# A change to a kernel

A Trainium2 kernel in Tile for eight cores. Each change is traced through the code before it is run; then its result is given, and at the end why.

## The inputs

From the reference program:

~~~python
D_MODEL = 1024
BATCH = 1
SEQ = 1024
DEPTH = 2
GRID_W = 64
CTX_LEN = 256
HEAD_DIM = 64
N_HEADS_TOTAL = D_MODEL // HEAD_DIM
A_HEADS = N_HEADS_TOTAL // 2
A_KV_HEADS = A_HEADS // 4
A_REP = A_HEADS // A_KV_HEADS
B_HEADS = N_HEADS_TOTAL // 4
C_HEADS = N_HEADS_TOTAL // 4
DIFF_DIM = HEAD_DIM // 2
WIN_H_MAX = 8
WIN_W = 16
Q_BLOCK = 128
FFN_DIM = ((8 * D_MODEL // 3 + 127) // 128) * 128
ROPE_THETA = 10000.0
EPS = 1e-6
IN_SIZES = (A_HEADS * HEAD_DIM, A_KV_HEADS * HEAD_DIM, A_KV_HEADS * HEAD_DIM,
            B_HEADS * HEAD_DIM, B_HEADS * HEAD_DIM, B_HEADS * HEAD_DIM,
            C_HEADS * HEAD_DIM, C_HEADS * HEAD_DIM, C_HEADS * HEAD_DIM)
IN_COLS = A_HEADS * HEAD_DIM + 2 * A_KV_HEADS * HEAD_DIM + 3 * B_HEADS * HEAD_DIM + 3 * C_HEADS * HEAD_DIM
kernel_name = "hybrid_gqa_natten_diffattn_convffn_prefix"
_drawn_inputs = setup_float32
def setup_float32(seed: int = 0) -> dict:
    key = jax.random.key(0)
    ks = jax.random.split(key, 26)
    D = D_MODEL
    def nrm(k, shape, s):
        return jax.random.normal(k, shape, jnp.float32) * s
    return {
        "x": nrm(ks[0], (BATCH, SEQ, D), 1.0),
        "c": nrm(ks[1], (BATCH, D), 1.0),
        "ctx": nrm(ks[2], (BATCH, CTX_LEN, D), 1.0),
        "c_ctx": nrm(ks[3], (D,), 1.0),
        "w_ada": nrm(ks[4], (DEPTH, D, 6 * D), 0.5 * D ** -0.5),
        "b_ada": nrm(ks[5], (DEPTH, 6 * D), 0.01),
        "g_norm1": 1.0 + nrm(ks[6], (DEPTH, D), 0.01),
        "w_in": nrm(ks[7], (DEPTH, D, IN_COLS), D ** -0.5),
        "gq_a": 1.0 + nrm(ks[8], (DEPTH, HEAD_DIM), 0.01),
        "gk_a": 1.0 + nrm(ks[9], (DEPTH, HEAD_DIM), 0.01),
        "gq_b": 1.0 + nrm(ks[10], (DEPTH, HEAD_DIM), 0.01),
        "gk_b": 1.0 + nrm(ks[11], (DEPTH, HEAD_DIM), 0.01),
        "rpb_b": nrm(ks[12], (DEPTH, B_HEADS, 2 * WIN_H_MAX - 1, 2 * WIN_W - 1), 0.02),
        "gq_c": 1.0 + nrm(ks[13], (DEPTH, DIFF_DIM), 0.01),
        "gk_c": 1.0 + nrm(ks[14], (DEPTH, DIFF_DIM), 0.01),
        "lambda_q1": nrm(ks[15], (DEPTH, DIFF_DIM), 0.1),
        "lambda_k1": nrm(ks[16], (DEPTH, DIFF_DIM), 0.1),
        "lambda_q2": nrm(ks[17], (DEPTH, DIFF_DIM), 0.1),
        "lambda_k2": nrm(ks[18], (DEPTH, DIFF_DIM), 0.1),
        "g_subln": 1.0 + nrm(ks[19], (DEPTH, 2 * DIFF_DIM), 0.01),
        "w_out": nrm(ks[20], (DEPTH, D, D), D ** -0.5),
        "g_norm2": 1.0 + nrm(ks[21], (DEPTH, D), 0.01),
        "w_up": nrm(ks[22], (DEPTH, D, 2 * FFN_DIM), D ** -0.5),
        "conv_w": nrm(ks[23], (DEPTH, 3, 2 * FFN_DIM), 3 ** -0.5),
        "conv_b": nrm(ks[24], (DEPTH, 2 * FFN_DIM), 0.01),
        "w_down": nrm(ks[25], (DEPTH, FFN_DIM, D), FFN_DIM ** -0.5),
    }
def setup_float32(seed=0):
    import zlib
    import numpy as np
    out = dict(_drawn_inputs(seed))
    spreads = {}
    factors = {'b_ada': 3.761,
     'g_norm1': 8.0,
     'gq_a': 8.0,
     'gk_a': 8.0,
     'gq_b': 8.0,
     'gk_b': 8.0,
     'rpb_b': 30.382,
     'gq_c': 8.0,
     'gk_c': 8.0,
     'lambda_q1': 8.0,
     'lambda_k1': 8.0,
     'lambda_q2': 8.0,
     'lambda_k2': 8.0,
     'g_subln': 42.158,
     'g_norm2': 8.0,
     'conv_b': 8.0}
    for name, (base, spread) in spreads.items():
        noise = np.random.default_rng([zlib.crc32(name.encode()), seed]).standard_normal(out[name].shape)
        drawn = base * np.exp(spread * noise) if base else spread * noise
        out[name] = __import__('jax').numpy.asarray(drawn.astype(out[name].dtype))
    for name, factor in factors.items():
        out[name] = (out[name] * factor).astype(out[name].dtype)
    return out
def setup_inputs():
    return {k: jnp.asarray(v).astype(jnp.bfloat16) for k, v in setup_float32(0).items()}
~~~

## The kernel

This version passes the check below. Parts that the changes do not touch are left out, as marked.

~~~python
import math
import numpy as np
import concourse.bass as bass
from concourse import mybir
BF = mybir.dt.bfloat16
F16 = mybir.dt.float16
F32 = mybir.dt.float32
ACTF = mybir.ActivationFunctionType
ALU = mybir.AluOpType
AX = mybir.AxisListType
ET = mybir.EngineType
GRP = [list(range(8))]
ALL = ("core_a", "core_b", "hbm")
EPS = 1e-6
P = 128
NT = 160
# ... lines 17 to 43 left out
def _mask_table():
    m = np.full((8, 128, 640), -1e30, np.float32)
    for p in range(8):
        r0 = 2 * _win_start(p)
        for q in range(128):
            r, c = 2 * p + q // 64, q % 64
            rs = min(max(r - 4, 0), 8)
            cs = min(max(c - 8, 0), 48)
# ... lines 52 to 59 left out
def kernel(tc, ins, outs):
    nc = tc.nc
    V, S, G, T = nc.vector, nc.scalar, nc.gpsimd, nc.tensor
# ... lines 63 to 81 left out
    with ExitStack() as es:
        cp = es.enter_context(tc.sbuf_pool(name="cst", bufs=1))
        ar = es.enter_context(tc.sbuf_pool(name="ar", bufs=1))
        wk = es.enter_context(tc.sbuf_pool(name="wk", bufs=1))
        pp = es.enter_context(tc.psum_pool(name="ps", bufs=1))
        dr = es.enter_context(tc.tile_pool(name="dr", bufs=1, space=bass.MemoryType.DRAM))
# ... lines 88 to 91 left out
        def aft(a, b):
            tc.add_manual_dep(a.ins, b.ins.name, mybir.DependencyInfo(mybir.DependencyClass.Sync, mybir.DependencyReason.DATA), reason="load order")
        def mm(out, lhsT, rhs, start=True, stop=True):
            return T.matmul(out, lhsT=lhsT, rhs=rhs, start=start, stop=stop)
        def order(a, b):
            tc.add_manual_dep(a.ins, b.ins.name, mybir.DependencyInfo(mybir.DependencyClass.NoSync, mybir.DependencyReason.DATA), reason="table order")
        LNEXP = "natural_log_exp_and_others"
        last_exp = [None]
        epst = cp.tile([P, 1], F32, name="epst")
        V.memset(epst[:], EPS)
        rowA = cp.tile([28, 128], BF, name="rowA")
        rowB = cp.tile([44, 128], BF, name="rowB")
        cbft = cp.tile([P, 384], BF, name="cbft")
        c16t = cp.tile([P, 1280], F16, name="c16t")
        nc.sync.dma_start(out=rowA[0:8], in_=ins["c"][0, :].rearrange("(k f) -> k f", f=128))
# ... lines 107 to 115 stand in the diff
        cin = ar.tile([32, 1024], BF, name="cin", offset=67584)
        nc.sync.dma_start(out=cin[:], in_=ins["ctx"][0])
        nc.scalar.dma_start(out=c16t[:], in_=d_c16[:, :])
        tload = S.preload_act_table_set(LNEXP)
        for nm, r, n in (("g_norm1", 0, 16), ("g_norm2", 16, 16)):
            nc.gpsimd.dma_start(out=rowB[r:r + n], in_=ins[nm][:, :].rearrange("l (k f) -> (l k) f", f=128))
        GR = {}
        r = 32
        for nm, d in (("gq_a", 64), ("gk_a", 64), ("gq_b", 64), ("gk_b", 64), ("gq_c", 32), ("gk_c", 32)):
            GR[nm] = r
            n = 128 // d
            nc.gpsimd.dma_start(out=rowB[r:r + 2].rearrange("p (j d) -> p j d", d=d), in_=ins[nm][:, :].unsqueeze(1).to_broadcast([2, n, d]))
            r += 2
        WIN = {"ckv": (1792, 512, 0), "akv": (512, 256, 8192), "cq": (1536, 256, 12288), "bkv": (1024, 512, 16384),
               "qa": (0, 512, 24576), "bq": (768, 256, 32768)}
        def load_win(l, w, names, after=None):
            for nm in names:
                c0, n, off = WIN[nm]
                w[nm] = ar.tile([P, 8, n], BF, name="win_%s%d" % (nm, l), offset=off)
                d = nc.sync.dma_start(out=w[nm][:], in_=ins["w_in"][l, :, c0:c0 + n].rearrange("(k p) n -> p k n", p=P))
                if after is not None:
                    aft(d, after)
        win = {}
        pid = nc.sync.partition_id()
        rope = cp.tile([P, 4, NT], F32, name="rope")
        nc.sync.dma_start(out=rope[:], in_=d_rope[bass.ds(pid, 1)].rearrange("o p a t -> (o p) a t"))
        ident16 = c16t[:, 0:128]
        b64, b32 = c16t[:, 128:256], c16t[:, 256:384]
        identb, onesb, flipb = cbft[:, 0:128], cbft[:, 128:256], cbft[:, 256:384]
        def sel(i, b):
            o = 384 + i * 224 + b * 32
            return c16t[:, o:o + 96]
        ones32 = cp.tile([P, 128], F32, name="ones32")
        G.memset(ones32[:], 1.0)
        mp64 = [cp.tile([P, 4, 65], F16, name="mp64_%d" % i) for i in range(2)]
        mp96 = [cp.tile([P, 4, 97], F16, name="mp96_%d" % i) for i in range(2)]
        mpx64 = cp.tile([P, 3, 65], F16, name="mpx64")
# ... lines 153 to 171 stand in the diff
        T.transpose(tp[:, 0:28], rowA[:], identb[0:28, 0:28])
        V.tensor_copy(vecA[:], tp[:, 0:28])
        xT = cp.tile([P, 8, NT], F32, name="xT")
        for hf in range(2):
            tp = pp.tile([P, 4, 256], BF, name="tpx", tag="t", bufs=6)
            for k in range(4):
                kk = hf * 4 + k
                T.transpose(tp[:, k, 0:128], xin[:, kk * 128:(kk + 1) * 128], identb)
                T.transpose(tp[:, k, 128:160], cin[:, kk * 128:(kk + 1) * 128], identb[0:32, 0:32])
            S.copy(xT[:, hf * 4:hf * 4 + 4, :], tp[:, :, 0:160])
        sc0 = cp.tile([P, 16], F32, name="sc0")
        se = cp.tile([P, 16], F32, name="se")
        S.activation(se[:], vecA[:, 0:16], ACTF.Exp, scale=-1.0)
# ... lines 185 to 191 left out
        mods = []
        def modulation(l):
            ps = pt("psm")
            for j in range(6):
                for k in range(8):
                    mm(ps[:, j * 4:j * 4 + 4], wada[l][:, k, j * 128:(j + 1) * 128], mv[:, k, :], k == 0, k == 7)
            pm = cp.tile([P, 6, 2], F32, name="pm%d" % l)
            psv = ps[:, 0:24].rearrange("p (j s) -> p j s", s=4)
            pa = cp.tile([P, 6, 2], F32, name="pa%d" % l)
            V.tensor_tensor(pa[:], psv[:, :, 0:2], vecA[:, 16 + 6 * l:22 + 6 * l].unsqueeze(2).to_broadcast([P, 6, 2]), ALU.add)
            V.tensor_tensor(pm[:], psv[:, :, 2:4], pa[:], ALU.add)
            return pm
        def mod_bcast(l, pm):
            mod = cp.tile([P, 8, 12], F32, name="mod%d" % l)
            with tc.collective(replica_groups=GRP, shared_outs=[mod[:]], sems=1) as cc:
                inc = cc.remote_dma_broadcast_einops(mod[:], pm[:].rearrange("p j s -> p (j s)"), remote_sem=cc.sems[0], repeat="R p f -> S p R f")
                cc.wait_inc(cc.sems[0], inc, acquire=[mod[:]])
                tr = cc.triggers[-1]
# ... lines 210 to 216 stand in the diff
        T.transpose(tp[:, 0:44], rowB[:], identb[0:44, 0:44])
        V.tensor_copy(vec[:], tp[:, 0:44])
        for j, (nm, sc) in enumerate((("gq_a", 0.125), ("gk_a", 1.0), ("gq_b", 0.125), ("gk_b", 1.0), ("gq_c", 32 ** -0.5), ("gk_c", 1.0))):
# ... lines 220 to 227 stand in the diff
        nc.gpsimd.dma_start(out=lrow[0:1, 256:384], in_=ins["g_subln"][:, :].rearrange("l d -> (l d)").unsqueeze(0))
        crow = [wk.tile([P, 128], BF, name="crow%d" % i, tag="crow%d" % i) for i in range(3)]
        cwf = ins["conv_w"][:, :, :].rearrange("l a (k f) -> (l a k) f", f=128)
        cbf_ = ins["conv_b"][:, :].rearrange("l (k f) -> (l k) f", f=128)
        nc.gpsimd.dma_start(out=crow[0][:], in_=cwf[0:128])
        nc.gpsimd.dma_start(out=crow[1][:], in_=cwf[128:256])
        nc.gpsimd.dma_start(out=crow[2][0:8], in_=cwf[256:264])
        nc.gpsimd.dma_start(out=crow[2][8:96], in_=cbf_)
        mask = cp.tile([P, 640], BF, name="mask")
        d = nc.sync.dma_start(out=mask[:], in_=d_mask[bass.ds(pid, 1)].rearrange("o p t -> (o p) t"))
        aft(d, tr0)
        id32 = cp.tile([P, 128], F32, name="id32")
        nc.gpsimd.dma_start(out=id32[:], in_=d_id32[:, :])
        R = dr.tile([4232], BF, name="R")
        zrow = cp.tile([1, 256], BF, name="zrow")
# ... lines 243 to 263 left out
        def late_setup():
# ... lines 265 to 287 left out
        def new_bias(l):
            biases.append(wk.tile([P, 4, 640], BF, name="bias%d" % l, tag="bias"))
        def build_bias(l, h):
# ... lines 291 to 298 left out
        rv = (0xFE40 >> (ppid * 2)) & 3
        MAN = {ET.PE, ET.Activation, ET.DVE, ET.Pool, ET.SP}
        class Norm:
# ... lines 302 to 312 left out
            def square(self, m0, n=1):
                S.activation(self.sq[:, m0:m0 + n, :self.W], xT[:, m0:m0 + n, :self.W], ACTF.Square)
            def summed(self, m):
                mm(self.ps[:, :self.W], onesb, self.sq[:, m, :self.W], m == 0, m == 7)
            def rstd(self):
                W = self.W
# ... lines 319 to 329 left out
            def apply(self, out, ox, oc, lo=None):
                W = self.W
                t = wk.tile([P, 8, NT], F32, name="tn", tag="tn")
# ... lines 333 to 364 left out
        for l in range(2):
            last = l == 1
            W = 128 if last else NT
            li = 0.8 - 0.6 * math.exp(-0.3 * l)
            lo = l == 0
            region = tc.manual_schedule(engines=MAN)
            region.__enter__()
            if nrm is None:
                nrm = Norm(0, 1, NT)
                for m in range(0, 8, 4):
                    nrm.square(m, 4)
                for m in range(8):
                    nrm.summed(m)
                nrm.rstd()
                nrm.scales()
# ... lines 380 to 398 stand in the diff
                    for part in range(2 if uselo else 1):
# ... lines 400 to 406 stand in the diff
                    S.activation(self.sq[:, 0:n, :Wn], self.pv[:, 0:n, :Wn], ACTF.Square, scale=1.0 / 16)
                def stat(self):
                    n, Wn = self.n, self.Wn
                    self.sv = pt("ss")[:, 0:480].rearrange("p (n t) -> p n t", t=NT)
                    mm(self.sv[:, 0:n, :Wn], self.blk, self.sq[:, 0:n, :Wn])
                    rs = self.rs = wk.tile([P, 3, NT], F32, name="rsh", tag="rsh", bufs=2)
                    S.activation(rs[:, 0:n, :Wn], self.sv[:, 0:n, :Wn], ACTF.Ln, bias=epst[:])
                    S.activation(rs[:, 0:n, :Wn], rs[:, 0:n, :Wn], ACTF.Exp, scale=-0.5)
                def rope(self, j0, n, g, which):
                    Wn = self.Wn
                    qn = wk.tile([P, 3, NT], F32, name="qn", tag="qn", bufs=2)
                    V.scalar_tensor_tensor(out=qn[:, 0:n, :Wn], in0=self.pv[:, j0:j0 + n, :Wn], scalar=g, in1=self.rs[:, j0:j0 + n, :Wn], op0=ALU.mult, op1=ALU.mult)
                    shf = wk.tile([P, 3, NT], F32, name="shf", tag="shf", bufs=2)
                    V.stream_shuffle(out=shf[:, 0:n, :Wn], in_=qn[:, 0:n, :Wn], mask=[i ^ 1 for i in range(32)])
                    t2 = wk.tile([P, 3, NT], F32, name="t2", tag="t2", bufs=2)
                    G.tensor_tensor(t2[:, 0:n, :Wn], shf[:, 0:n, :Wn], rope[:, which + 1, :Wn].unsqueeze(1).to_broadcast([P, n, Wn]), ALU.mult)
                    V.tensor_tensor(qn[:, 0:n, :Wn], qn[:, 0:n, :Wn], rope[:, which, :Wn].unsqueeze(1).to_broadcast([P, n, Wn]), ALU.mult)
                    return qn, t2
                def do_A(self, j0, n, g, dest, head0, between=None):
                    Wn = self.Wn
                    qn, t2 = self.rope(j0, n, g, 0)
                    if between is not None:
                        between()
                    for par in range(2):
                        sl = slice(64 * par, 64 * par + 64)
                        V.tensor_tensor(dest[0:64, head0 + par:head0 + 2 * n:2, :Wn], qn[sl, 0:n, :Wn], t2[sl, 0:n, :Wn], ALU.add)
                def do_B(self, j0, n, g, dest, head0):
                    Wn = self.Wn
                    for par in range(2):
                        sl = slice(64 * par, 64 * par + 64)
                        V.scalar_tensor_tensor(out=dest[0:64, head0 + par:head0 + 2 * n:2, :Wn], in0=self.pv[sl, j0:j0 + n, :Wn], scalar=g[sl], in1=self.rs[sl, j0:j0 + n, :Wn], op0=ALU.mult, op1=ALU.mult)
                def do_C1(self, g):
                    Wn = self.Wn
                    qn, t2 = self.rope(0, 2, g, 2)
                    V.tensor_tensor(qn[:, 0:2, :Wn], qn[:, 0:2, :Wn], t2[:, 0:2, :Wn], ALU.add)
                    hi = self.hi = wk.tile([P, 2, NT], F16, name="chi", tag="chi", bufs=2)
                    S.copy(hi[:, :, :Wn], qn[:, 0:2, :Wn])
                    lw = self.lw = wk.tile([P, 2, NT], F16, name="clo", tag="clo", bufs=2)
                    V.tensor_tensor(lw[:, :, :Wn], qn[:, 0:2, :Wn], hi[:, :, :Wn], ALU.subtract)
                def do_C2(self, dest, hb, lb):
                    Wn = self.Wn
                    for m0, n in ((0, 3), (3, 3), (6, 2)):
                        ps = pt("psc")
                        for m in range(m0, m0 + n):
                            c0 = (m - m0) * NT
                            mm(ps[0:96, c0:c0 + Wn], sel(m % 4, hb), self.hi[:, m // 4, :Wn], True, False)
                            mm(ps[0:96, c0:c0 + Wn], sel(m % 4, lb), self.lw[:, m // 4, :Wn], False, True)
                        src = ps[0:96, 0:480].rearrange("p (n t) -> p n t", t=NT)[:, 0:n, :Wn]
                        if m0 == 3:
                            V.tensor_copy(dest[0:96, m0:m0 + n, :Wn], src)
                        else:
                            S.copy(dest[0:96, m0:m0 + n, :Wn], src)
            def vproj(vt, a, b, np_, part):
                ps = pt("pv")
                if part == 0:
                    for (w, cs, c0, n) in ((win["akv"], 128, 0, 128), (win["bkv"], 256, 128, 256)):
                        for k in range(8):
                            mm(ps[0:np_, c0:c0 + n], h16[:, k, a:b], w[:, k, cs:cs + n], k == 0, k == 7)
                    S.copy(vt[0:np_, 0:6, 0:64], ps[0:np_, 0:384].rearrange("p (n d) -> p n d", d=64))
                else:
                    for k in range(8):
# ... lines 468 to 506 stand in the diff
            def load_wu(ci):
                t = ar.tile([P, 8, 512], BF, name="wu%d_%d" % (l, ci), offset=WUOFF[ci % 4])
# ... lines 509 to 529 stand in the diff
                src = ins["w_out"][l].rearrange("(a s h f) n -> s f a h n", a=2, s=2, h=4)[s]
# ... lines 531 to 538 stand in the diff
            O16 = wk.tile([P, 8 * NT], F16, name="O16", tag="sq8")[:, 0:1024].rearrange("p (k s d) -> p k s d", k=8, s=2)
            oc = wk.tile([P, 4, 64], F32, name="oc", tag="oc")
            xA = kABx[:].rearrange("p h r t -> p h (r t)")
            xC = kCx[:].rearrange("p h r t -> p h (r t)")
            def subln(ocv, dst):
                sq = wk.tile([P, 4, 64], F32, name="sqo", tag="sqo")
                n = ocv.shape[1]
                G.tensor_tensor(sq[:, 0:n], ocv, ocv, ALU.mult)
                rr = wk.tile([P, 4], F32, name="rr", tag="rr")
                V.tensor_reduce(out=rr[:, 0:n], in_=sq[:, 0:n], axis=AX.X, op=ALU.add)
                S.activation(rr[:, 0:n], rr[:, 0:n], ACTF.Ln, scale=1.0 / 64, bias=epst[:])
                S.activation(rr[:, 0:n], rr[:, 0:n], ACTF.Exp, scale=-0.5)
                G.tensor_tensor(sq[:, 0:n], ocv, rr[:, 0:n].unsqueeze(2).to_broadcast([P, n, 64]), ALU.mult)
                G.tensor_tensor(dst, sq[:, 0:n], gsubs[l][:].unsqueeze(1).to_broadcast([P, n, 64]), ALU.mult)
            class Quad:
# ... lines 554 to 559 stand in the diff
                    self.nkx = 5 if ty == "B" else 8
                    self.nk = self.nkx + 2
                    self.mp = (mp96 if ty == "C" else mp64)[idx % 2]
                    self.pts = {}
                    self.nM = 4
                def kidx(self, u):
                    return {"A": self.g, "B": 2 + u, "C": 4 * self.g + u}[self.ty]
                def kt_ap(self, u, kt):
# ... lines 568 to 577 stand in the diff
                        if self.ty == "B":
                            return vr[:, bass.ds(rv + kt, 1), blk * 66:blk * 66 + 65].rearrange("p o t -> p (o t)")
                        return vr[:, kt, blk * 66:blk * 66 + 65]
                    return vct[:, kt - self.nkx, blk * 66:blk * 66 + 65]
                def M(self, u):
                    D, ty, Kr = self.D, self.ty, self.Kr
# ... lines 584 to 610 stand in the diff
                        V.tensor_reduce(out=self.mp[:, :, D], in_=nm[:, :, 0:n], axis=AX.X, op=ALU.min)
                def Mfin(self):
                    D = self.D
                    mr = pt("mr")
                    for u in range(4):
                        mm(mr[0:D + 1, u * 128:(u + 1) * 128], self.mp[:, u, :], ident16)
                    S.copy(self.Q[D:D + 1, self.q0:self.q0 + 4, 0:128], mr[D:D + 1, :].rearrange("p (u t) -> p u t", u=4))
                def E(self, kt):
# ... lines 619 to 629 stand in the diff
                    S.activation(pe[:], st[:], ACTF.Exp)
                    self.pts[kt] = pe
                def PV(self, kt):
                    if kt == 0:
                        self.o = po("o")
                    for u in range(4):
                        mm(self.o[:, u * 66:u * 66 + 65], self.pts[kt][:, u * 128:(u + 1) * 128], self.v_ap(u, kt), kt == 0 and u == 0, kt == self.nk - 1 and u == 3)
                def N(self):
                    ty, g = self.ty, self.g
                    ov = self.o[:, 0:264].rearrange("p (u d) -> p u d", d=66)
                    rc = wk.tile([P, 4], F32, name="rc", tag="rc", bufs=2)
                    V.reciprocal(rc[:], ov[:, :, 64])
                    if ty != "C":
                        dst = O16[:, 0:4, g, :] if ty == "A" else O16[:, 4:8, 0, :]
# ... lines 644 to 651 left out
            class CtxQuad:
                def __init__(self):
# ... lines 654 to 657 left out
                    self.O16c = wk.tile([P, 4, 64], F16, name="O16c", tag="O16c")
# ... lines 659 to 679 left out
                def Mfin(self):
                    mr = pt("mrc")
                    for j in range(3):
                        mm(mr[0:65, j * 128:(j + 1) * 128], mpx64[:, j, :], ident16)
                    S.copy(QA[64:65, :, 128:160], mr[64:65, 0:256].rearrange("p (u t) -> p u t", t=32))
                    S.copy(QB[64:65, :, 128:160], mr[64:65, 256:384].rearrange("p (u t) -> p u t", t=32))
                    mr = pt("mrd")
                    for j in range(2):
                        mm(mr[0:97, j * 128:(j + 1) * 128], mpx96[:, j, :], ident16)
                    for j in range(2):
                        S.copy(QC[96:97, j:8:2, 128:160], mr[96:97, j * 128:(j + 1) * 128].rearrange("p (u t) -> p u t", t=32))
                def E(self, set_):
                    st = pt("stc")
# ... lines 693 to 707 stand in the diff
                        self.o = po("ocx")
                    o, pc = self.o, self.pc
                    for h in range(1 if set_ < 2 else 4):
                        for c in range(2):
                            if set_ < 2:
                                mm(o[:, set_ * 66:set_ * 66 + 65], pc[:, set_, c, :], vct[:, c, set_ * 66:set_ * 66 + 65], c == 0, c == 1)
                            else:
                                blk = (2 + h) if set_ == 2 else (6 + h)
                                mm(o[32 * h:32 * h + 32, set_ * 66:set_ * 66 + 65], pc[:, set_, c, 32 * h:32 * h + 32], vct[:, c, blk * 66:blk * 66 + 65], c == 0, c == 1)
                def N(self):
                    ov = self.o[:, 0:330].rearrange("p (u d) -> p u d", d=66)
                    rc = wk.tile([P, 5], F32, name="rcx", tag="rcx")
                    V.reciprocal(rc[:], ov[:, :, 64])
                    V.tensor_scalar(rc[:, 4:5], rc[:, 4:5], lams[l][:], None, op0=ALU.mult)
                    V.tensor_tensor(self.O16c[:, 0:3, :], ov[:, 0:3, 0:64], rc[:, 0:3].unsqueeze(2).to_broadcast([P, 3, 64]), ALU.mult)
                    ot = wk.tile([P, 4, 64], F32, name="otc", tag="ot", bufs=2)
                    V.tensor_tensor(ot[:, 0:2], ov[:, 3:5, 0:64], rc[:, 3:5].unsqueeze(2).to_broadcast([P, 2, 64]), ALU.mult)
                    occ = wk.tile([P, 1, 64], F32, name="occ", tag="occ")
                    G.tensor_tensor(occ[:], ot[:, 0:1], ot[:, 1:2], ALU.subtract)
                    subln(occ[:], self.O16c[:, 3:4, :])
            OT = wk.tile([P, 8, NT], F16, name="OT", tag="hlo")
            def out_half(hf):
                tp = pp.tile([P, 4, 128], F16, name="tpo", tag="t", bufs=6)
                for k in range(4):
                    T.transpose(tp[:, k, :], O16[:, 4 * hf + k].rearrange("p s d -> p (s d)"), ident16)
                (S.copy if hf else V.tensor_copy)(OT[:, 4 * hf:4 * hf + 4, 0:128], tp[:])
            def out_ctx(O16c):
                tp = pp.tile([P, 2, 128], F16, name="tpoc", tag="t", bufs=6)
# ... lines 736 to 764 stand in the diff
            for qi, q in enumerate(quads):
                for u in range(q.nM):
                    at(start - 13 + 2 * u, q.M, u)
                at(start - 3, q.Mfin)
                for kt in range(q.nk):
                    at(start + kt, q.E, kt)
                    at(start + kt + LAG, q.PV, kt)
                at(start + q.nk - 1 + LAG, q.N)
                if q is quads[-1]:
                    at(start + 5, out_half, 0)
                if not last and q is quads[-2]:
                    at(start + 6, out_ctx, cq_.O16c)
                start += q.nk
# ... lines 778 to 783 stand in the diff
                d = nc.sync.dma_start(out=wd[:, k0:k0 + n, :], in_=ins["w_down"][l, k0 * 128:(k0 + n) * 128, :].rearrange("(k p) n -> p k n", p=P))
            load_wd(0, 7)
            W2 = 130 if last else 164
            mod = mods[l]
            def resid(ps, m, chunk, cx):
                V.scalar_tensor_tensor(out=xT[:, m, 0:128], in0=ps[:, 0:128], scalar=mod[:, 8 * chunk + m, 0:1], in1=xT[:, m, 0:128], op0=ALU.mult, op1=ALU.add)
                if not last:
                    V.scalar_tensor_tensor(out=xT[:, m, 128:160], in0=ps[:, cx:cx + 32], scalar=mod[:, 8 * chunk + m, 1:2], in1=xT[:, m, 128:160], op0=ALU.mult, op1=ALU.add)
            big = [pt("pwo") for _ in range(4)]
            psm = [big[m // 2][:, (m % 2) * 160:(m % 2) * 160 + 160] for m in range(8)]
            for m in range(8):
                for k in range(4):
                    mm(psm[m][:, :W], wo[:, k, m * 128:(m + 1) * 128], OT[:, k, :W], k == 0 and m % 2 == 0, False)
            out_half(1)
            nrm = Norm(l, 2, W)
# ... lines 799 to 816 left out
            cc = hcol[1]
            inc = cc.remote_dma_broadcast_einops(halv, hm[:].rearrange("p k c -> p (k c)"), remote_sem=cc.sems[0], repeat="R p f -> S p R f")
            cc.wait_inc(cc.sems[0], inc, acquire=[halv])
# ... lines 820 to 838 left out
            if not last:
                win = {}
            for ci in range(11):
# ... lines 842 to 860 left out
                if last and ci in (1, 2, 3, 4):
                    hf = ci % 2
# ... lines 863 to 903 left out
            else:
                every = [ar.tile([P, 8, 256], BF, name="every%d" % c, offset=8192 + 4096 * c) for c in range(4)]
                with tc.collective(replica_groups=GRP, shared_outs=[e[:] for e in every], sems=4) as cc:
                    for c in range(4):
                        cs = slice(c * 256, c * 256 + 256)
# ... lines 909 to 915 left out
                        inc = cc.remote_dma_broadcast_einops(every[c][:], om[:], remote_sem=cc.sems[c], repeat="R p f -> S p R f")
                        cc.wait_inc(cc.sems[c], inc, acquire=[every[c][:]])
# ... lines 918 to 923 left out
~~~

## The check

Each version is built for the chip and then run in the instruction-level simulator with its race detector on. The run must end, and the outputs must be finite and agree with the reference within bounds. A version can fail by a data race, a semaphore race, a deadlock, NaN or inf, wrong values, a read of memory that it has not written, or a refusal by the build. The simulator fills memory that was never written with NaN and refuses most reads of bytes that still belong to an earlier tile. Tile gives a tile its slot at its first write; tiles of one tag take their slots in the order in which the code first writes them, while other ready work may be reordered; a deadlock over slots is found when the kernel is built.

## Change 1, to the kernel above

~~~diff
--- before.py
+++ after.py
@@ -107,9 +107,7 @@
         nc.scalar.dma_start(out=rowA[8:16], in_=ins["c_ctx"][:].rearrange("(k f) -> k f", f=128))
         nc.scalar.dma_start(out=rowA[16:28], in_=ins["b_ada"][:, :].rearrange("l (k f) -> (l k) f", f=128))
         nc.scalar.dma_start(out=cbft[:], in_=d_cbf[:, :])
-        wada = []
-        for l in range(2):
-            wada.append(ar.tile([P, 8, 768], BF, name="wada%d" % l, offset=40960 + 12288 * l))
+        wada = [ar.tile([P, 8, 768], BF, name="wada0", offset=40960)]
         nc.sync.dma_start(out=wada[0][:], in_=ins["w_ada"][0].rearrange("(k p) n -> p k n", p=P))
         xin = ar.tile([P, 1024], BF, name="xin", offset=65536)
         nc.sync.dma_start(out=xin[:], in_=ins["x"][0])
@@ -153,19 +151,20 @@
         mpx96 = cp.tile([P, 2, 97], F16, name="mpx96")
         for t in mp64 + mp96 + [mpx64, mpx96]:
             G.memset(t[:], 0.0)
-        kABm = cp.tile([65, 6, NT], F16, name="kABm")
-        G.memset(kABm[64:65], 1.0)
-        kCm = cp.tile([97, 8, NT], F16, name="kCm")
-        G.memset(kCm[96:97], 1.0)
+        kABm = cp.tile([64, 6, NT], F16, name="kABm")
+        kCm = cp.tile([96, 8, NT], F16, name="kCm")
         vm = cp.tile([P, 10, 66], F16, name="vm")
         G.memset(vm[:], 1.0)
         vcm = cp.tile([32, 10, 66], F16, name="vcm")
         G.memset(vcm[:], 1.0)
         hal = cp.tile([P, 10, 8, 4], F16, name="hal")
         G.memset(hal[:], 0.0)
-        QA = cp.tile([65, 8, NT], F16, name="QA")
-        QB = cp.tile([65, 4, NT], F16, name="QB")
-        QC = cp.tile([97, 8, NT], F16, name="QC")
+        QA = cp.tile([P, 8, NT], F16, name="QA")
+        QB = cp.tile([P, 4, NT], F16, name="QB")
+        QC = cp.tile([P, 8, NT], F16, name="QC")
+        V.memset(QA[64:128], 0.0)
+        V.memset(QB[64:128], 0.0)
+        V.memset(QC[96:128], 0.0)
         vecA = cp.tile([P, 28], F32, name="vecA")
         vec = cp.tile([P, 44], F32, name="vec")
         tp = pp.tile([P, 1024], BF, name="tpv", tag="t", bufs=6)
@@ -210,7 +209,7 @@
             mods.append(mod[:].rearrange("p r (j s) -> p (r j) s", s=2))
             return tr
         tr0 = mod_bcast(0, modulation(0))
-        load_win(0, win, ("ckv", "akv", "bkv", "cq", "qa", "bq"), tr0)
+        load_win(0, win, ("akv", "bkv", "ckv", "qa", "bq", "cq"), tr0)
         gq = {}
         gsc = cp.tile([P, 12], F32, name="gsc")
         tp = pp.tile([P, 1024], BF, name="tpw", tag="t", bufs=6)
@@ -220,8 +219,6 @@
             V.tensor_scalar(gsc[:, 2 * j:2 * j + 2], vec[:, GR[nm]:GR[nm] + 2], sc, None, op0=ALU.mult)
             for l in range(2):
                 gq[nm, l] = gsc[:, 2 * j + l:2 * j + l + 1]
-        d = nc.sync.dma_start(out=wada[1][:], in_=ins["w_ada"][1].rearrange("(k p) n -> p k n", p=P))
-        aft(d, tr0)
         lrow = cp.tile([1, 384], BF, name="lrow")
         for j, nm in enumerate(("lambda_q1", "lambda_k1", "lambda_q2", "lambda_k2")):
             nc.gpsimd.dma_start(out=lrow[0:1, 0:256].rearrange("o (l j d) -> o l j d", l=2, d=32)[:, :, j, :], in_=ins[nm][:, :].unsqueeze(0))
@@ -380,19 +377,21 @@
             h16 = wk.tile([P, 8, 164], F16, name="h16", tag="h16")[:, :, 0:NT]
             hlo = wk.tile([P, 8, NT], F16, name="hlo", tag="hlo") if lo else None
             nrm.apply(h16, 0, 128, hlo)
-            kABr = ar.tile([65, 8, 6, NT], F16, name="kABr%d" % l, offset=40960)
-            kCr = ar.tile([97, 8, 8, NT], F16, name="kCr%d" % l, offset=56320)
+            kABr = ar.tile([P, 8, 6, NT], F16, name="kABr%d" % l, offset=40960)
+            kCr = ar.tile([P, 8, 8, NT], F16, name="kCr%d" % l, offset=56320)
             vr = ar.tile([P, 8, 660], F16, name="vr%d" % l, offset=76800)
             vct = ar.tile([P, 2, 660], F16, name="vct%d" % l, offset=87360)
             vcr = ar.tile([32, 8, 660], F16, name="vcr%d" % l, offset=90016)
-            kABx = ar.tile([65, 6, 8, 32], F16, name="kABx%d" % l, offset=97792)
-            kCx = ar.tile([97, 8, 8, 32], F16, name="kCx%d" % l, offset=100864)
-            kABf = kABr[:].rearrange("p r h t -> p r (h t)")
-            kCf = kCr[:].rearrange("p r h t -> p r (h t)")
+            kABx = ar.tile([P, 6, 8, 32], F16, name="kABx%d" % l, offset=100608)
+            kCx = wk.tile([P, 8, 8, 32], F16, name="kCx%d" % l, tag="tn")
+            V.memset(kABr[64:128], 1.0)
+            kABf = kABr[0:64].rearrange("p r h t -> p r (h t)")
+            kCf = kCr[0:96].rearrange("p r h t -> p r (h t)")
             class Heads:
                 def __init__(self, n, Wn, blk):
                     self.n, self.Wn, self.blk = n, Wn, blk
                     self.pst = pt("hd")
+                    self.first = True
                     self.pv = self.pst[:, 0:480].rearrange("p (n t) -> p n t", t=NT)
                 def proj(self, tiles, uselo=False):
                     Wn = self.Wn
@@ -400,7 +399,8 @@
                         hx = (h16, hlo)[part]
                         for j, (w, cs) in tiles:
                             for k in range(8):
-                                mm(self.pv[:, j, :Wn], w[:, k, cs:cs + 128], hx[:, k, :Wn], j == 0 and k == 0 and part == 0, j == self.n - 1 and k == 7 and part == uselo)
+                                mm(self.pv[:, j, :Wn], w[:, k, cs:cs + 128], hx[:, k, :Wn], self.first, j == self.n - 1 and k == 7 and part == uselo)
+                                self.first = False
                 def square(self):
                     n, Wn = self.n, self.Wn
                     self.sq = wk.tile([P, 3, NT], F16, name="sqh", tag="sqh", bufs=2)
@@ -468,39 +468,31 @@
                         mm(ps[0:np_, 0:256], h16[:, k, a:b], win["ckv"][:, k, 256:512], k == 0, k == 7)
                     S.copy(vt[0:np_, 6:10, 0:64], ps[0:np_, 0:256].rearrange("p (n d) -> p n d", d=64))
             wi = win
-            kc = Heads(2, NT, b32)
-            kc.proj(((0, (wi["ckv"], 0)), (1, (wi["ckv"], 128))), lo)
-            kc.square()
+            gath = tc.collective(replica_groups=GRP, shared_outs=[kABf, kCf, vr[:], vcr[:]], sems=4)
+            gc = gath.__enter__()
+            gw, gtr = [], []
+            def send(o, m):
+                i = len(gw)
+                gw.append((i, gc.remote_dma_broadcast_einops(o, m, remote_sem=gc.sems[i], repeat="R p f -> S p R f"), o))
+                gtr.append(gc.triggers[-1])
             ka = Heads(3, NT, b64)
-            ka.proj(((0, (wi["akv"], 0)),))
-            kc.stat()
-            ka.proj(((1, (wi["bkv"], 0)), (2, (wi["bkv"], 128))))
+            ka.proj(((0, (wi["akv"], 0)), (1, (wi["bkv"], 0)), (2, (wi["bkv"], 128))))
             ka.square()
-            kc.do_C1(gq["gk_c", l])
             vproj(vm, 0, 128, P, 0)
             ka.stat()
             vproj(vm, 0, 128, P, 1)
             ka.do_A(0, 1, gq["gk_a", l], kABm, 0, lambda: ka.do_B(1, 2, gq["gk_b", l], kABm, 2))
-            kc.do_C2(kCm, 3, 4)
+            send(kABf, kABm[:].rearrange("p h t -> p (h t)"))
+            send(vr[:], vm[:].rearrange("p n d -> p (n d)"))
+            V.memset(kCr[96:128], 1.0)
+            kc = Heads(2, NT, b32)
+            kc.proj(((0, (wi["ckv"], 0)), (1, (wi["ckv"], 128))), lo)
+            kc.square()
             vproj(vcm, 128, 160, 32, 0)
-            if l == 0:
-                pm1 = modulation(1)
+            kc.stat()
             vproj(vcm, 128, 160, 32, 1)
-            outs_ = [kABf, kCf, vr[:], vcr[:]]
-            if l == 0:
-                mod1 = cp.tile([P, 8, 12], F32, name="mod1")
-                outs_.append(mod1[:])
-            with tc.collective(replica_groups=GRP, shared_outs=outs_, sems=5) as cc:
-                sends = [(kCf, kCm[:].rearrange("p h t -> p (h t)")), (vr[:], vm[:].rearrange("p n d -> p (n d)")),
-                         (kABf, kABm[:].rearrange("p h t -> p (h t)")), (vcr[:], vcm[:].rearrange("p n d -> p (n d)"))]
-                if l == 0:
-                    sends.append((mod1[:], pm1[:].rearrange("p j s -> p (j s)")))
-                incs = [cc.remote_dma_broadcast_einops(o, m, remote_sem=cc.sems[i], repeat="R p f -> S p R f") for i, (o, m) in enumerate(sends)]
-                for i, (o, m) in enumerate(sends):
-                    cc.wait_inc(cc.sems[i], incs[i], acquire=[o])
-                trig = cc.triggers[3]
-            if l == 0:
-                mods.append(mod1[:].rearrange("p r (j s) -> p (r j) s", s=2))
+            send(vcr[:], vcm[:].rearrange("p n d -> p (n d)"))
+            kc.do_C1(gq["gk_c", l])
             wo = ar.tile([P, 8, 1024], BF, name="wo%d" % l, offset=0)
             wus = {}
             WUOFF = [16384, 24576, 32768, 93184]
@@ -509,21 +501,23 @@
                 for u in range(2):
                     nc.sync.dma_start(out=t[:, :, u * 256:(u + 1) * 256], in_=ins["w_up"][l, :, u * 2816 + ci * 256:u * 2816 + ci * 256 + 256].rearrange("(k p) n -> p k n", p=P))
                 wus[ci] = t
+            q0 = Heads(3, W, b64)
+            q0.proj(((0, (wi["qa"], 0)), (1, (wi["qa"], 128)), (2, (wi["qa"], 256))))
+            q0.square()
+            kc.do_C2(kCm, 3, 4)
+            send(kCf, kCm[:].rearrange("p h t -> p (h t)"))
+            for i, inc, o in gw:
+                gc.wait_inc(gc.sems[i], inc, acquire=[o])
+            gath.__exit__(None, None, None)
+            trig = gtr[-1]
+            q1 = Heads(3, W, b64)
+            q1.proj(((0, (wi["qa"], 384)), (1, (wi["bq"], 0))))
+            q0.stat()
+            q1.proj(((2, (wi["bq"], 128)),))
+            q1.square()
+            q0.do_A(0, 3, gq["gq_a", l], QA, 0)
+            q1.stat()
             qc = Heads(2, W, b32)
-            qc.proj(((0, (wi["cq"], 0)), (1, (wi["cq"], 128))), lo)
-            qc.square()
-            q0 = Heads(3, W, b64)
-            q0.proj(((0, (wi["qa"], 0)),))
-            qc.stat()
-            q0.proj(((1, (wi["qa"], 128)), (2, (wi["qa"], 256))))
-            q0.square()
-            qc.do_C1(gq["gq_c", l])
-            q1 = Heads(3, W, b64)
-            q1.proj(((0, (wi["qa"], 384)),))
-            q0.stat()
-            qc.do_C2(QC, 2, 0)
-            q1.proj(((1, (wi["bq"], 0)), (2, (wi["bq"], 128))))
-            q1.square()
             for q4 in range(4):
                 nc.sync.dma_start(out=vct[32 * q4:32 * q4 + 32], in_=vcr[:, q4:8:4, :])
             for s in range(2):
@@ -531,8 +525,13 @@
                 for a in (0, 1):
                     d = nc.sync.dma_start(out=wo[64 * s:64 * s + 64, 4 * a:4 * a + 4, :], in_=src[:, a])
                     aft(d, trig)
-            for ci in range(3):
-                load_wu(ci)
+            load_wu(0)
+            if l == 0:
+                wada.append(ar.tile([P, 8, 768], BF, name="wada1", offset=28672))
+                nc.sync.dma_start(out=wada[1][:], in_=ins["w_ada"][1].rearrange("(k p) n -> p k n", p=P))
+            else:
+                load_wu(1)
+                load_wu(2)
             halv = hal[:, 1:9].rearrange("p r k c -> p r (k c)")
             new_bias(l)
             bias = biases[l]
@@ -554,6 +553,7 @@
                 def __init__(self, ty, g, idx):
                     self.ty, self.g = ty, g
                     self.D = 96 if ty == "C" else 64
+                    self.R = P
                     self.Kr = kCr if ty == "C" else kABr
                     self.Kx = xC if ty == "C" else xA
                     self.Q, self.q0 = {"A": (QA, 4 * g), "B": (QB, 0), "C": (QC, 4 * g)}[ty]
@@ -568,10 +568,10 @@
                     D = self.D
                     if kt < self.nkx:
                         if self.ty == "B":
-                            return self.Kr[0:65, bass.ds(rv + kt, 1), 2 + u, 0:128].rearrange("p o t -> p (o t)")
-                        return self.Kr[0:D + 1, kt, self.kidx(u), 0:128]
+                            return self.Kr[:, bass.ds(rv + kt, 1), 2 + u, 0:128].rearrange("p o t -> p (o t)")
+                        return self.Kr[:, kt, self.kidx(u), 0:128]
                     c = kt - self.nkx
-                    return self.Kx[0:D + 1, self.kidx(u), c * 128:(c + 1) * 128]
+                    return self.Kx[:, self.kidx(u), c * 128:(c + 1) * 128]
                 def v_ap(self, u, kt):
                     blk = {"A": self.g, "B": 2 + u, "C": 6 + 2 * self.g + u // 2}[self.ty]
                     if kt < self.nkx:
@@ -584,27 +584,27 @@
                     if u == 0:
                         self.nm = wk.tile([P, 4, 3], F32, name="nm", tag="nm", bufs=3)
                     nm = self.nm
-                    qx = self.Q[0:D, self.q0 + u, 0:128]
+                    qx = self.Q[:, self.q0 + u, 0:128]
                     if ty == "B":
                         sx = pt("sx")
                         mm(sx[:], identb, bias[:, u, 0:512], True, False)
-                        mm(sx[:], qx, Kr[0:64, bass.ds(rv, 4), 2 + u, 0:128], False, True)
+                        mm(sx[:], qx, Kr[:, bass.ds(rv, 4), 2 + u, 0:128], False, True)
                         V.tensor_reduce(out=nm[:, u, 0:1], in_=sx[:], axis=AX.X, op=ALU.max, negate=True)
                         sx = pt("sx")
                         mm(sx[:, 0:128], identb, bias[:, u, 512:640], True, False)
-                        mm(sx[:, 0:128], qx, Kr[0:64, bass.ds(rv + 4, 1), 2 + u, 0:128], False, True)
-                        mm(sx[:, 128:384], qx, xA[0:64, 2 + u, :])
+                        mm(sx[:, 0:128], qx, Kr[:, bass.ds(rv + 4, 1), 2 + u, 0:128], False, True)
+                        mm(sx[:, 128:384], qx, xA[:, 2 + u, :])
                         V.tensor_reduce(out=nm[:, u, 1:2], in_=sx[:, 0:384], axis=AX.X, op=ALU.max, negate=True)
                     else:
                         ki = self.kidx(u)
                         for hf in range(2):
                             sx = pt("sx")
-                            mm(sx[:], qx, Kr[0:D, 4 * hf:4 * hf + 4, ki, 0:128])
+                            mm(sx[:], qx, Kr[:, 4 * hf:4 * hf + 4, ki, 0:128])
                             V.tensor_reduce(out=nm[:, u, hf:hf + 1], in_=sx[:], axis=AX.X, op=ALU.max, negate=True)
                         if u % 2 == 1:
                             sc_ = pt("sc")
                             for v in (u - 1, u):
-                                mm(sc_[:, (v % 2) * 256:(v % 2) * 256 + 256], self.Q[0:D, self.q0 + v, 0:128], self.Kx[0:D, self.kidx(v), :])
+                                mm(sc_[:, (v % 2) * 256:(v % 2) * 256 + 256], self.Q[:, self.q0 + v, 0:128], self.Kx[:, self.kidx(v), :])
                             V.tensor_reduce(out=nm[:, u - 1:u + 1, 2], in_=sc_[:].rearrange("p (a b) -> p a b", a=2), axis=AX.X, op=ALU.max, negate=True)
                     if u == 3:
                         n = 2 if ty == "B" else 3
@@ -619,11 +619,11 @@
                     D, Q, q0, ty = self.D, self.Q, self.q0, self.ty
                     st = pt("st")
                     if ty == "A":
-                        mm(st[:], self.kt_ap(0, kt), Q[0:65, q0:q0 + 4, 0:128])
+                        mm(st[:], self.kt_ap(0, kt), Q[:, q0:q0 + 4, 0:128])
                     else:
                         for u in range(4):
                             w = ty == "B" and kt < self.nkx
-                            mm(st[:, u * 128:(u + 1) * 128], self.kt_ap(u, kt), Q[0:D + 1, q0 + u, 0:128], True, not w)
+                            mm(st[:, u * 128:(u + 1) * 128], self.kt_ap(u, kt), Q[:, q0 + u, 0:128], True, not w)
                             if w:
                                 mm(st[:, u * 128:(u + 1) * 128], bias[:, u, kt * 128:(kt + 1) * 128], identb, False, True)
                     pe = wk.tile([P, 512], F16, name="pe", tag="pe", bufs=12)
@@ -693,15 +693,15 @@
                     for c in range(2):
                         rk = slice(128 * c, 128 * c + 128)
                         if set_ < 2:
-                            mm(st[:, c * 128:(c + 1) * 128], xA[0:65, set_, rk], QA[0:65, 4 * set_:4 * set_ + 4, 128:160])
+                            mm(st[:, c * 128:(c + 1) * 128], xA[:, set_, rk], QA[:, 4 * set_:4 * set_ + 4, 128:160])
                         else:
                             for h in range(4):
                                 o_ = st[:, c * 128 + 32 * h:c * 128 + 32 * h + 32]
                                 if set_ == 2:
-                                    mm(o_, xA[0:65, 2 + h, rk], QB[0:65, h, 128:160])
+                                    mm(o_, xA[:, 2 + h, rk], QB[:, h, 128:160])
                                 else:
                                     m = 2 * h + set_ - 3
-                                    mm(o_, xC[0:97, m, rk], QC[0:97, m, 128:160])
+                                    mm(o_, xC[:, m, rk], QC[:, m, 128:160])
                     S.activation(self.pc[:, set_].rearrange("p c t -> p (c t)"), st[:, 0:256], ACTF.Exp)
                 def PV(self, set_):
                     if set_ == 0:
@@ -736,29 +736,48 @@
                 for a in range(2):
                     T.transpose(tp[:, a, :], O16c[:, 2 * a:2 * a + 2].rearrange("p s d -> p (s d)"), ident16)
                 S.copy(OT[:, :, 128:160], tp[:].rearrange("p a (h t) -> p (a h) t", t=32))
-            quads = [Quad("C", 0, 0), Quad("C", 1, 1), Quad("A", 0, 0)]
+            quads = [Quad("A", 0, 0), Quad("A", 1, 1), Quad("B", 0, 0), Quad("C", 0, 0)]
             if not last:
                 cq_ = CtxQuad()
                 quads.append(cq_)
-            quads += [Quad("A", 1, 1), Quad("B", 0, 0)]
+            quads.append(Quad("C", 1, 1))
             events = {}
             def at(pos, f, *a):
                 events.setdefault(pos, []).append((f, a))
             def x_copy(d, s_):
                 G.tensor_copy(d[:].rearrange("p h r t -> p r h t"), s_[:, :, :, 128:160])
-            at(-14, x_copy, kCx, kCr)
-            at(-4, q0.do_A, 0, 3, gq["gq_a", l], QA, 0)
-            at(-2, x_copy, kABx, kABr)
-            at(-3, q1.stat)
-            at(1, q1.do_A, 0, 1, gq["gq_a", l], QA, 6, lambda: q1.do_B(1, 2, gq["gq_b", l], QB, 0))
-            if l == 0:
-                at(8, late_setup)
-            for h in range(4):
-                at(10 + 2 * h, build_bias, l, h)
             hcol = [None]
             def halo_entry():
-                hcol[0] = tc.collective(replica_groups=GRP, shared_outs=[halv], sems=1)
+                o = [halv]
+                if l == 0:
+                    o.append(mod1[:])
+                hcol[0] = tc.collective(replica_groups=GRP, shared_outs=o, sems=2)
                 hcol.append(hcol[0].__enter__())
+            if l == 0:
+                mod1 = cp.tile([P, 8, 12], F32, name="mod1")
+                pm1 = []
+                mods.append(mod1[:].rearrange("p r (j s) -> p (r j) s", s=2))
+            def mod1_send():
+                cc = hcol[1]
+                inc = cc.remote_dma_broadcast_einops(mod1[:], pm1[0][:].rearrange("p j s -> p (j s)"), remote_sem=cc.sems[1], repeat="R p f -> S p R f")
+                cc.wait_inc(cc.sems[1], inc, acquire=[mod1[:]])
+                load_wu(1)
+                load_wu(2)
+            at(-14, x_copy, kABx, kABr)
+            at(-12, qc.proj, ((0, (wi["cq"], 0)),), lo)
+            at(-10, qc.proj, ((1, (wi["cq"], 128)),), lo)
+            at(-10, qc.square)
+            at(-8, q1.do_A, 0, 1, gq["gq_a", l], QA, 6, lambda: q1.do_B(1, 2, gq["gq_b", l], QB, 0))
+            at(-6, qc.stat)
+            for h in range(4):
+                at(-5 + 2 * h, build_bias, l, h)
+            at(2, qc.do_C1, gq["gq_c", l])
+            at(4, x_copy, kCx, kCr)
+            at(7, qc.do_C2, QC, 2, 0)
+            if l == 0:
+                at(12, late_setup)
+                at(14, lambda: pm1.append(modulation(1)))
+                at(18, mod1_send)
             at(12, halo_entry)
             start = 0
             LAG = 3
@@ -778,6 +797,10 @@
             for pos in sorted(events):
                 for f, a in events[pos]:
                     f(*a)
+            if not last:
+                G.memset(QA[64:65], 0.0)
+                G.memset(QB[64:65], 0.0)
+                G.memset(QC[96:97], 0.0)
             load_wu(3)
             wd = ar.tile([P, FFT, 1024], BF, name="wd%d" % l, offset=40960)
             def load_wd(k0, n, after=None):
~~~

### Trace

1. Hunks in order.
 - `wada`: only `wada0` (offset 40960) is made at the top; `wada1` is dropped there.
 - K tiles: `kABm` becomes 64 rows and `kCm` 96 rows, with the ones row removed. `QA`, `QB`, `QC` become 128 rows; `V.memset` zeroes rows 64:128, 64:128 and 96:128.
 - `load_win` order changes, and the old `wada[1]` load goes.
 - `kABr`, `kCr`, `kABx` become P rows; `kABx` moves to 100608; `kCx` moves to `wk` tag "tn". `kABr[64:128]` is memset to 1.0; `kABf`, `kCf` are the low rows.
 - `Heads.first` replaces the start flag.
 - One collective `gath` with 4 sems has interleaved sends; `mod1` leaves it.
 - The q0/q1/qc order changes. `wada1` is loaded at 28672 in layer 0.
 - Matmuls use all 128 rows. Quads are reordered, events moved, and `halo_entry` takes 2 sems and `mod1`. `G.memset` clears the max rows after the events of layer 0.

2. Arena layout. Offsets step as elements or bytes? `wada0` is [P,8,768] BF, 12288 bytes per partition, and the old spacing was 12288, so offsets are bytes. `kABr` is 8·6·160·2 = 15360, so 40960..56320. `kCr` is 8·8·160·2 = 20480, so 56320..76800. `vr` is 10560, so 76800..87360. `vct` is 2640, so 87360..90000. `vcr` is 10560, so 90016..100576. `kABx` is 6·8·32·2 = 3072, so 100608..103680.
 The old `kABx` at 97792 overlapped `vcr`, which made it wait for the `vct` loads. At 100608 it is free of that; the old `kCx` ended at 100864+4096 = 104960, so the arena is no larger.

3. `kCx` in `wk` tag "tn". It is 8·8·32·2 = 4096 bytes; `tn` is [P,8,160] F32 = 5120 bytes, so the slot is not enlarged. With `wk` bufs=1, `tn` has one slot. `nrm.apply(h16...)` writes `tn` first, before `kCx`. `kCx` is first written by `x_copy` at 4. Its last readers are C quads and `cq_`. The next `tn` is the second Norm's apply after the quads, written later in code. Order is tn, kCx, tn, kCx, tn. Does any tile of that tag fall between and wait on something after it? The printed `tn` use is only in `apply`. This closes.

4. `kABr` rows 64:128 hold 1.0 from `V.memset(kABr[64:128], 1.0)`; rows 0:64 come from the gather. Row 64 multiplies the Q max row; rows 65:127 of Q are zero from the memset. For `kCr[96:128]` the same holds.
 `V.memset(kABr[64:128])` starts at partition 64 with 64 rows, and `kCr[96:128]` at 96 with 32 rows; both are quadrant starts.
 Order against earlier owners: `kABr0` at 40960..56320 overlaps `wada0` at 40960..53248, whose last readers are modulation(0) matmuls. These precede tr0, and Tile tracks that release. `kCr` overlaps `xin` (65536..67584) and `cin` (67584..69632), read by early transposes. In layer 1 these bytes were `wd0` (FFT·2048 = 22·2048 = 45056, so 40960..86016), read by layer 0's down projection, also in earlier code.
 Remote writes are the harder matter: another core may send into this core's `kABr` while it still reads `wada0` or `wd0`. The collective's ready handshake covers declared `shared_outs`; `kABf` and `kCf` are listed. That is like the previous form.

5. Are the unsent rows of `x_copy` covered? `x_copy(kABx, kABr)` copies `d[:]`, all 128 partitions, columns 128:160. Source rows 0:64 are gathered and 64:128 are ones, all 160 columns. `kABx` row 64 is therefore 1.0. `kCx` likewise. GpSimd reads and writes SBUF only, legal. A Pool copy over all partitions following a DVE memset is ordered by Tile.

6. Is `kABm` wholly written? [64,6,160]: do_A(0,1) with `head0`=0 writes heads 0 and 1; do_B(1,2) with `head0`=2 writes 2,4 then 3,5. All six heads and 160 columns. `kCm` [96,8,160]: do_C2 writes m 0..7, rows 0:96. Good.

7. Max pass. `qx = self.Q[:, ...]` now includes row 64, the max row. In `M`, row 64 must be zero before `Mfin`, or the scores shift by a per-query constant. Layer 0: the memset gives row 64 = 0. M for u runs from start-13 to start-7 and Mfin at start-3 writes rows for heads q0..q0+3, columns 0:128. Different quads use disjoint heads, so M precedes Mfin per head. In layer 1, `G.memset(QA[64:65], 0.0)` resets it. With `QC[96:97]`, row 96. `do_A` and `do_B` write `dest[0:64]`, and do_C2 writes `dest[0:96]`, so other rows stay zero. Is row 64 of `kABr` one and 65..127 of Q zero? Yes.

8. CtxQuad: its M part is left out, lines 659 to 679. It may read `QA[0:64, ...]`, unchanged from before, with `xA[0:64]`. Both operands keep K equal if untouched. Its Mfin then writes columns 128:160. E uses 128 rows. `xC[:, m, rk]`, `QC[:, m, 128:160]` match.

9. Timeline with real numbers. nk: A 10, A 10, B 7, C 10, ctx, C 10. Quad starts: A0 0, A1 10, B 20, C0 27, ctx 37, C1 later. The printed loop uses `q.nM`, `q.nk`, and ctx's are left out.
 - A0's M at -13, -11, -9, -7: reads `QA` heads 0..3 and `xA` on odd u. `kABx` x_copy at -14 precedes. `q0.do_A(0,3)` gives heads 0..5 before events.
 - A1's M at -3, -1, 1, 3: heads 4..7; 6,7 come from `q1.do_A` at -8. Good. kABr ready.
 - B's M at 7..13: `QB` from q1.do_B at -8; bias h=0..3 at -5,-3,-1,1. Good.
 - C0's M at 14,16,18,20: `QC` from do_C2 at 7, kCx at 4. Good. C1 later.
 - `qc.stat` -6, after `square` at -10. The C1 event at 2 precedes do_C2 at 7.
 - ctx M begins 24: needs kABx, kCx, QC, fine. `vct` loaded by DMA before.
 For E at A0 kt 0 at 0, Mfin at -3. Good.

10. `Heads.first`: old flag start was j==0,k==0,part==0. With `qc.proj(((0,..),), lo)` then `qc.proj(((1,..),), lo)`: the first call runs part 0 and 1 for j 0; the second runs j 1. Start fires once only. `stop` fires at j==1, k==7, part==uselo (True==1). For `lo` False in layer 1, part==False is 0. The first start clears the whole bank's bits on all four quadrants; j=1 finds clear bits and overwrites. Good. Two-part order for kc: part 0 j 0, j 1, part 1 j 0, j 1, first only once. Good.

11. PSUM slots: `pt` holds tag "t" bufs 6 presumably, `pp.tile([...], tag="t", bufs=6)`. Live long holders matter. `qc.pst` is allocated before events but first written at -12; slot comes at first write. It lives until do_C1 at 2, which reads `pv`. Its `stat` takes another. `q1.pst` lives until -8. Between -12 and 2, `qc` occupies one slot of 6, and rotating tiles use the other 5, less `q1`'s until -8. If slots rotate in strict order, the tile six later than qc must wait until do_C1's release; with manual_schedule program order, the tensor queue would then block before do_C1's inputs, giving a deadlock. Do the releases need anything later on PE? At -12..2: A0 M's sx, Mfin's mr, E's st and others, then do_C1 at 2, whose inputs from PE are those of `qc.proj` (-12, -10) and `qc.stat` (-6). With a pool that hands out any free slot, at least 4 remain.

12. Is allocation any free slot or a ring? The old code supplies evidence: `q1.pst` first written before events, then held until do_A at 1, while M events at -13..-7 wrote more than six "t" tiles: C quad M, 2 sx per u ×4 plus 2 sc = 10. q1 was held across these and passed, so allocation is from a free pool, as the described scheduler does. Now holders: q0 released before; q1 (written early) held until -8; its `sv` from `q1.stat` is released after its Ln. qc from -12. At most two held. Safe.

13. `rsh` tag bufs=2: order of first writes: ka.stat, kc.stat, q0.stat, q1.stat, qc.stat. kc's rs is read in do_C1 before q0.stat; ka's in do_A before. q0's rs is read in q0.do_A before q1.stat. qc.stat at -6 needs q0's slot: free. `sqh` bufs=2: ka, kc, q0, q1, qc; ka's is read by ka.stat before kc.square, q0.square takes ka's; q1.square needs kc's, read by kc.stat earlier; qc.square at -10 needs q0's, read by q0.stat. Good. `chi`/`clo` bufs 2: kc then qc. `qn`, `shf`, `t2` bufs 2: each consumed in place.

14. `hlo` tag: `OT` shares tag "hlo". `qc.proj` with lo reads `hlo` at -12 and -10. `OT` is first written by out_half(0) at last start+5 or out_ctx, later. Safe. `h16` is read by qc at -10; the next h16 write comes after the quads. `O16` shares tag "sq8": first write at A0 N, after Norm's sq. Safe.

15. Arena hazards of `win` against `wo`, `wu`, `wada1`. `win` offsets: ckv 0..8192, akv 8192..12288, cq 12288..16384, bkv 16384..24576, qa 24576..32768, bq 32768..36864. `wo` at 0..16384 overlaps `ckv`, `akv` and `cq`. `wo` DMAs are traced in the code before events, at the `for s in range(2)` loop, while `qc.proj` reads `win["cq"]` at -12, after.

16. Follow it. `wo` [P,8,1024] BF is 16384 bytes at 0, covering `cq` at 12288..16384. Old code ran `qc.proj` before the `wo` DMA. In the new code the `wo` DMA is issued first; then `mm(self.pv[:, j, :Wn], w[:, k, cs:cs + 128], ...)` with `w = wi["cq"]` reads the earlier tile. Could `wo` be delayed by the release instead? The release depends on all accessors of `cq`, the later-traced projections included, so `wo`'s write would wait for the matmuls at -12 and -10. Release is generated after tracing ("depends on all accessors"), so the DMA may merely wait. But then SP's in-order queue matters, since the region includes ET.SP in `MAN`.

17. Would waiting SP block anything needed for the projections? On SP the `vct` loads precede `wo`; after `wo`, `load_wu(0)` (16384..24576, over `bkv`), `wada1` (28672..40960, over `qa` and `bq`). Work between on PE before -12: q1.stat, then x_copy on Pool, A0 M's first at -13 reading kABr, QA. None depends on `wo` or a later SP load. `build_bias` begins at -5 and comes after. So PE reaches `qc.proj` without SP, releases `cq`, and `wo` proceeds. No cycle. Whether explicit-offset `ar` tiles behave so: wu, every and win reuse the same bytes by this mechanism.

18. `wada1` 28672+12288 = 40960, touching but not overlapping `kABr`. It overlaps `wu1` (24576..32768) and `wu2` (32768..40960), loaded in `mod1_send` at 18, after modulation(1) at 14. `wus[1]` and `wus[2]` exist before the FFN. `wu3` at 93184..101376 overlaps `vcr` and `kABx` (now at 100608); loaded after the events. Good.
 modulation(1) at 14 uses `mv`, `vecA`, constants, fine. In SP order `wada1`'s DMA waits qa/bq reads, done before events.

19. Collectives. `gath` opens, sends 4, sems 0..3, waits all, exits. `halo_entry` at 12 opens with 2 sems and stays open; `mod1_send` at 18 waits `cc.sems[1]`; the halo send later uses `cc.sems[0]`. At 12 order: late_setup was appended before halo_entry; 14 and 18 follow. `mod1` lambda binds at call time. `hcol[1]` is the entered context. In layer 1, sems=2 with one unused; the Trainium skill does not say that an unused one is illegal, and the old `sems=5` left one unused in layer 1 too. `mods[1]` is consumed by the layer 0 tail's Norm for layer 1, later.
 `shared_outs` of `mod1[:]` never written before: fine as an output.

20. Late resets: `G.memset(QA[64:65])` starts at partition 64, one row; after all readers. `new` rows for columns 128:160 cleared too; in layer 1 W=128 only. Layer 1 `hp` matmuls read QA columns 0:128. SBUF growth: Q tiles grow only in partitions, none in bytes per partition; `wada1` leaves no constant growth.

21. Weighing: the riskiest access is `qc.proj` reading `win["cq"]` after the `wo` DMAs over the same bytes are written in code. It closes because the overlay's first write waits on the release formed from every accessor, and PE needs no SP work before -10. Second is the max row read in `M`, closed for layer 1 by the three memsets after the events of layer 0. The forecast is a pass, with the `cq` overlay and left-out ctx lines the residual doubt.

Verdict before the run: it passes the check (chance of passing: 62 in 100).

### Result

The version produced NaN or inf.

~~~text
concourse.bass_interp.WorkerFailure: Worker process crashed during simulation: 1 (exit code 1), 2 (exit code 1), 3 (exit code 1), 4 (exit code 1), 5 (exit code 1), 8 (exit code 1)
Worker 1 raised bass_rust.NonfiniteError: tpoc_1552 has 32768 nan elements, 100%
(The other workers' errors are in this exception's `raised`, and on stderr.)
~~~

## Trying a fix

The message names `tpoc`, whose 32768 elements are its full [128, 2, 128], all NaN. Only `out_ctx` fills it, from `cq_.O16c`, which `CtxQuad.N` writes. The sets run 0 to 4 (`ov` spans five blocks of 66), so `nk` is likely 5 and `N` runs at `start + 5 - 1 + 3`, `start + 7`. The change puts `cq_` second from the end, so `q is quads[-2]` now picks `cq_` itself, and `out_ctx` runs at its `start + 6`, before `N`: the transposes read unwritten bytes. Before the change `quads[-2]` was the quad after `cq_`. A repair must trace `out_ctx` after `N`. Tying it to `quads[-1]`, now the quad after `cq_`, restores the old distance. `out_half(0)` needs only the A quads, long finished, and can stay.

~~~diff
--- before.py
+++ after.py
@@ -792,5 +792,5 @@
                 if q is quads[-1]:
                     at(start + 5, out_half, 0)
-                if not last and q is quads[-2]:
+                if not last and q is quads[-1]:
                     at(start + 6, out_ctx, cq_.O16c)
                 start += q.nk
~~~

With the starts 37 for `cq_` and 42 for the last C quad, `N` runs at 44 and `out_ctx` at 48, before the loop over `events` ends and before `OT` is read. No tile or byte is added; one short `tag="t"` tile moves by a few positions, after `out_half(0)` at 47. What remains is a fault hidden behind this one: the halo collective with `mod1`, the `wd` overlay, or the layer 1 row resets, which the failing run may not have reached. Chance of passing: 85 in 100.

The patched version passed the check.

The pass confirms that `out_ctx` had to be traced after `CtxQuad.N`; it does not show that no other schedule slip is left, and the patched version was not run on a chip. The patch cures the fault and gives up nothing of the change. The positions 44, 47 and 48 rest on `nk` being 5, which stands in left-out lines. `at(start + 5, out_half, 0)` still hangs on `quads[-1]`: sound in this order, but as dependent on it.

## Why change 1 failed

The rule is Tile's: it orders conflicting accesses to one tile as the code writes them, so a read traced first cannot get the later value. `sorted(events)` fixes that order here. Before the change `N` stood at 37 and `out_ctx` at 41.

On a chip (not run) harm follows from the code: old SBUF bytes go into `OT[:, :, 128:160]`, which no printed line rewrites, and `resid` adds the result to `xT`.

The trace in hindsight. Step 9 went wrong. It tabulated the starts and the M events but stopped at "C1 later" and never placed `out_ctx` or `cq_`'s `N`. Step 14 mentioned `out_ctx` only as a writer of `OT` ("later. Safe") and did not ask who had written the `O16c` it reads.

Step 1 noted the reordered quads, yet no step tested the position-based condition `q is quads[-2]`. The five blocks in `CtxQuad.N` and the starts that step 9 had listed were enough to compare the two events.

Step 21 therefore ranked the wrong access as riskiest. Step 20 also cites `hp` matmuls, a name that no printed line contains; the reads meant are those of `M` and `E`. Step 3's slot order "tn, kCx, tn, kCx, tn" is one `tn` short: `nrm.apply(h16, 0, 128, hlo)` also runs at the top of layer 1, so two `tn` tiles stand between the two `kCx` tiles, which did no harm here. The patched version keeps the `wo`-over-`cq` order that steps 16 and 17 questioned.

To carry over. When a list of scheduled work is reordered, re-evaluate every condition that names an entry by index (`quads[-2]`, `quads[-1]`) and compute the position of each consumer event against its producer's, from the new starts.
